# A change to a kernel

A Trainium2 kernel in raw Bass. Each change is traced through the code before it is run; then its result is given, and at the end why.

## The inputs

From the reference program:

~~~python
D_MODEL = 1024
BATCH = 1
SEQ = 1024
DEPTH = 1
CHUNK = 64
Q_BLOCK = 128
EPS = 1e-6
GLA_HEADS = 4
GLA_DK = 64
GLA_DV = 128
GLA_RANK = 16
GLA_TAU = 16.0
SB_HEADS = 8
SB_DH = 64
MEM_LEN = 256
MEM_HEADS = 4
MEM_DH = D_MODEL // MEM_HEADS
PEER_HEADS = 8
PEER_NKEYS = 128
PEER_N = PEER_NKEYS * PEER_NKEYS
PEER_DQ = 256
PEER_TOPK = 16
PEER_TOK_BLOCK = 128
GLA_QK = GLA_HEADS * GLA_DK
GLA_V = GLA_HEADS * GLA_DV
SB_W = SB_HEADS * SB_DH
MIX_W = GLA_V + SB_W
_SPLIT_SIZES = (GLA_QK, GLA_QK, GLA_V, GLA_V, GLA_RANK, SB_W, SB_W, SB_W)
IN_COLS = sum(_SPLIT_SIZES)
kernel_name = "hybrid_gla_stickbreak_peer_block"
_drawn_inputs = setup_inputs
def setup_inputs(seed: int = 0) -> dict:
    key = jax.random.key(seed)
    ks = jax.random.split(key, 24)
    nrm = jax.random.normal
    f32 = jnp.float32
    L, D = DEPTH, D_MODEL
    def gain(k, shape):
        return 1.0 + 0.02 * nrm(k, shape, f32)
    return {
        "x": nrm(ks[0], (BATCH, SEQ, D), f32),
        "mem": nrm(ks[1], (BATCH, MEM_LEN, D), f32),
        "g_mix": gain(ks[2], (L, D)),
        "w_in": nrm(ks[3], (L, D, IN_COLS), f32) * D ** -0.5,
        "w_alpha_up": nrm(ks[4], (L, GLA_RANK, GLA_QK), f32) * GLA_RANK ** -0.5,
        "b_alpha": 0.1 * nrm(ks[5], (L, GLA_QK), f32),
        "g_gla_out": gain(ks[6], (L, GLA_DV)),
        "w_out": nrm(ks[7], (L, MIX_W, D), f32) * MIX_W ** -0.5,
        "g_mem_q": gain(ks[8], (L, D)),
        "g_mem_kv": gain(ks[9], (L, D)),
        "w_mq": nrm(ks[10], (L, D, D), f32) * D ** -0.5,
        "w_mkv": nrm(ks[11], (L, D, 2 * D), f32) * D ** -0.5,
        "w_mo": nrm(ks[12], (L, D, D), f32) * D ** -0.5,
        "g_ffn": gain(ks[13], (L, D)),
        "w_pq": nrm(ks[14], (L, D, PEER_HEADS * PEER_DQ), f32) * D ** -0.5,
        "sub_keys": nrm(ks[15], (L, PEER_HEADS, 2, PEER_NKEYS, PEER_DQ // 2), f32) * (PEER_DQ // 2) ** -0.5,
        "peer_u": nrm(ks[16], (L, PEER_N, D), f32) * D ** -0.5,
        "peer_v": nrm(ks[17], (L, PEER_N, D), f32) * (PEER_HEADS * PEER_TOPK) ** -0.5,
        "g_final": gain(ks[18], (D,)),
    }
def setup_inputs(seed=0):
    import zlib
    import numpy as np
    out = dict(_drawn_inputs(seed))
    spreads = {}
    factors = {'g_mix': 2.894,
     'b_alpha': 3.241,
     'g_gla_out': 6.735,
     'g_mem_q': 8.0,
     'g_mem_kv': 8.0,
     'g_ffn': 64.0,
     'g_final': 8.446}
    for name, (base, spread) in spreads.items():
        noise = np.random.default_rng([zlib.crc32(name.encode()), seed]).standard_normal(out[name].shape)
        drawn = base * np.exp(spread * noise) if base else spread * noise
        out[name] = __import__('jax').numpy.asarray(drawn.astype(out[name].dtype))
    for name, factor in factors.items():
        out[name] = (out[name] * factor).astype(out[name].dtype)
    return out
~~~

## The kernel

This version passes the check below. Parts that the changes do not touch are left out, as marked.

~~~python
from contextlib import ExitStack
import concourse.bass as bass
from concourse import mybir
F32 = mybir.dt.float32
F32R = mybir.dt.float32r
U32 = mybir.dt.uint32
ALU = mybir.AluOpType
ACT = mybir.ActivationFunctionType
AX = mybir.AxisListType.X
ds = bass.ds
P = 128
SEQ = 1024
D = 1024
KT = D // P
NB = SEQ // P
HALF = 512
# ... lines 17 to 24 left out
PH, NKEYS, TOPK = 8, 128, 16
# ... lines 26 to 29 left out
class Chain:
    def __init__(self, eng, sem):
        self.eng, self.sem, self.n = eng, sem, 0
    def __call__(self, ins):
        self.n += 1
        ins.then_inc(self.sem, 1)
        self.eng.wait_ge(self.sem, self.n)
    def restart(self):
        self.eng.sem_clear(self.sem)
        self.n = 0
def wait_alone(co, eng, sem, value):
    eng.wait_ge(sem, value)
    eng.sem_inc(co.steps, 1)
# ... lines 43 to 61 left out
    def sb(self, name, shape, dt=F32, ctx=None):
        return (ctx or self.ctx).enter_context(self.nc.sbuf_tensor(name, shape, dt))
# ... lines 64 to 85 left out
def rstd_steps(link, nc, ms, v, t, y):
    for _ in range(2):
        link(nc.vector.tensor_tensor(t, y, y, ALU.mult))
        link(nc.vector.tensor_tensor(t, t, v, ALU.mult))
        link(nc.vector.tensor_scalar(t, t, -0.5, 1.5, ALU.mult, ALU.add))
        link(nc.vector.tensor_tensor(y, y, t, ALU.mult))
def norm_phase(co, name, tok, nb, gain, feat, rstd, loads=()):
    nc = co.nc
    sem = lambda n: co.sem(f"{name}_{n}")
    landed = [sem(f"landed{i}") for i in range(len(loads))]
    sums_a, var_ready, guess_ready, rstd_ready = sem("sums_a"), sem("var_ready"), sem("guess_ready"), sem("rstd_ready")
    scaled, turned, gained, hi_ready, act_done, done = (sem("scaled"), sem("turned"), sem("gained"), sem("hi_ready"),
                                                        sem("act_done"), sem("done"))
    parted = sem("parted")
    per = nb // max(1, len(loads))
    S = 2
    hi, lo = feat
    with ExitStack() as cx:
        ms = co.sb(f"{name}_ms", [P, nb], ctx=cx)
        var = co.sb(f"{name}_var", [P, nb], ctx=cx)
        tmp = co.sb(f"{name}_tmp", [P, nb], ctx=cx)
# ... lines 107 to 109 left out
        junk = [cx.enter_context(nc.psum_tensor(f"{name}_junk{j}", [P, D], F32)) for j in range(2)]
# ... lines 111 to 177 left out
    def __init__(self, co, name, ctx, n, per, piece, raw_slots=4, U=4):
        self.co, self.n, self.per, self.piece, self.R, self.U = co, n, per, piece, raw_slots, U
        sem = lambda what: co.nc.alloc_semaphore(name=f"{name}_{what}")
        self.landed = [sem(f"landed{j}") for j in range(raw_slots)]
        self.hi_ready, self.ready, self.used = sem("hi_ready"), sem("ready"), sem("used")
        self.raw = co.sb(f"{name}_raw", [P, raw_slots, KT * P], ctx=ctx)
        self.hi = co.sb(f"{name}_hi", [P, 2, KT * P], F32R, ctx=ctx)
        self.lo = co.sb(f"{name}_lo", [P, 2, KT * P], F32R, ctx=ctx)
        self.fetched = False
    def ahead(self):
        self.co.upcoming = self
# ... lines 189 to 198 left out
        U, R, n = self.U, self.R, self.n
# ... lines 200 to 268 left out
def token_gemm_phase(co, name, act_t, nb, w, evac, loads=(), beside=None):
# ... lines 270 to 277 left out
    with ExitStack() as cx:
        banks = [cx.enter_context(nc.psum_tensor(f"{name}_bank{j}", [P, HALF], F32)) for j in range(nb)]
# ... lines 280 to 330 left out
def decay_phase(co, act_t, w_alr, w_up, b_alpha, decay):
# ... lines 332 to 334 left out
    gate_ready, log_ready, reset_ready, done, act_done = (sem("gate_ready"), sem("log_ready"), sem("reset_ready"),
                                                         sem("done"), sem("act_done"))
    split = sem("split")
    with ExitStack() as cx:
# ... lines 339 to 342 left out
        gate = co.sb("decay_gate", [P, 2, SEQ], ctx=cx)
# ... lines 344 to 347 left out
        pr = cx.enter_context(nc.psum_tensor("decay_pr", [P, SEQ], F32))
        pg = cx.enter_context(nc.psum_tensor("decay_pg", [P, 2, SEQ], F32))
# ... lines 350 to 407 left out
def gla_phase(co, feat, tok, decay, act_t, w, out):
    nc = co.nc
    sem = lambda n: co.sem(f"gla_{n}")
    args, exps, operands, values = sem("args"), sem("exps"), sem("operands"), sem("values")
    scores, turned, turned_sb, masked = sem("scores"), sem("turned"), sem("turned_sb"), sem("masked")
    sums, state_ready, o_full, o_free = sem("sums"), sem("state_ready"), sem("o_full"), sem("o_free")
    done, act_done, consts = sem("done"), sem("act_done"), sem("consts")
# ... lines 415 to 418 left out
    with ExitStack() as cx:
# ... lines 420 to 433 left out
        ps = lambda n, shape: cx.enter_context(nc.psum_tensor(n, shape, F32))
# ... lines 435 to 610 left out
def gla_norm_phase(co, heads, tok, ms, gain, mix_t):
    nc = co.nc
    sem = lambda n: co.sem(f"glanorm_{n}")
    var_ready, guess_ready, gate_ready, scaled, turned, done, act_done, loaded, free = (
        sem("var_ready"), sem("guess_ready"), sem("gate_ready"), sem("scaled"), sem("turned"), sem("done"),
        sem("act_done"), sem("loaded"), sem("free"))
    hi_ready = sem("hi_ready")
    R = NB * GLA_HEADS
    with ExitStack() as cx:
        small = co.sb("glanorm_small", [P, 4, R], ctx=cx)
        g = co.sb("glanorm_gain", [P, 1], ctx=cx)
        pt = [cx.enter_context(nc.psum_tensor(f"glanorm_pt{j}", [P, GLA_HEADS, P], F32)) for j in range(2)]
        block = cx.enter_context(nc.Block())
        _, var, tmp, rstd = (small[:, j, :] for j in range(4))
        gate = tok[:, T_OG - 1, :, :]
# ... lines 626 to 632 left out
        def _(dve):
# ... lines 634 to 642 left out
            for b in range(NB):
                dve.wait_ge(gate_ready, b + 1)
                for h in range(GLA_HEADS):
                    oh = heads[:, 0, b, h * GLA_DV:(h + 1) * GLA_DV]
                    last = nc.vector.scalar_tensor_tensor(oh, oh, rstd[:, b * GLA_HEADS + h:b * GLA_HEADS + h + 1],
# ... lines 648 to 654 left out
        def _(pe):
            for b in range(NB):
# ... lines 657 to 659 left out
                for h in range(GLA_HEADS):
                    last = nc.tensor.transpose(pt[b % 2][:, h, :], heads[:, 0, b, h * P:(h + 1) * P], co.ident[:, :])
                last.then_inc(turned, 1)
        @block.scalar
        def _(act):
# ... lines 665 to 672 left out
            for b in range(NB):
                act.wait_ge(turned, b + 1)
                nc.scalar.activation(mix_t[0][:, 0:GLA_HEADS, b * P:(b + 1) * P], pt[b % 2][:, :, :], ACT.Copy,
                                     scale=g[:, 0:1]).then_inc(hi_ready, 1)
    co.end_phase()
def stick_phase(co, feat, tok, spare, mix_t, negtri, negone):
# ... lines 679 to 683 left out
    q_ready, k_ready, v_ready, act_done, hi_ready = sem("q_ready"), sem("k_ready"), sem("v_ready"), sem("act_done"), sem("hi_ready")
# ... lines 685 to 687 left out
    S = 4
    rounds = [[(1, j)] for j in range(2 * QB - 1, QB - 1, -1)] + [[(1, j), (0, j)] for j in range(QB - 1, -1, -1)]
    work = [(h, th, j, max(0, j - QB * th) * P) for r in rounds for th, j in r for h in range(2)]
    before = [max([n for n in range(m) if work[n][:2] == w[:2]], default=m - 2) for m, w in enumerate(work)]
# ... lines 692 to 695 left out
    ended = [w[:2] for w in work if w[2] == 0]
# ... lines 697 to 700 left out
    with ExitStack() as cx:
# ... lines 702 to 710 left out
        pz = [cx.enter_context(nc.psum_tensor(f"stick_pz{j}", [P, HALF], F32)) for j in range(S)]
        po = [[cx.enter_context(nc.psum_tensor(f"stick_po{h}{j}", [P, HALF], F32)) for j in range(NH)] for h in range(2)]
        block = cx.enter_context(nc.Block())
        @block.gpsimd
        def _(pool):
            co.clear_stale(pool)
            pool.sem_inc(carry_ready, C)
            with pool.Fori(0, SB_HEADS // 2) as pr:
# ... lines 719 to 723 left out
                for m in range(N + 2):
                    if m < N:
# ... lines 726 to 730 left out
                        if carries[m]:
# ... lines 732 to 737 left out
                            if c1 < HALF:
                                pool.wait_ge(carry_ready, sum(adds) * pr + (upto(adds, before[m]) + C))
                                ins = pool.tensor_tensor(new[:, c1:], old[:, c1:], sps[:, s, c1:], ALU.add)
# ... lines 741 to 747 left out
        def _(act):
# ... lines 749 to 751 left out
            nc.scalar.activation(tri[:, :], negtri[:, :], ACT.Copy).then_inc(tri_ready, 1)
            def queries(pr):
                nc.scalar.activation(qp[:, :], feat[:, ds(pr, 1), :].rearrange("p o t -> p (o t)"), ACT.Copy,
                                     scale=SB_DH ** -0.5).then_inc(q_ready, 1)
            queries(0)
            with act.Fori(0, SB_HEADS // 2) as pr:
                link.restart()
                for m in range(N + 2):
                    if m < N:
# ... lines 761 to 765 left out
                        nc.scalar.activation(t[:, s, c0:], t[:, s, c0:], ACT.Ln, bias=1.0).then_inc(logs, 1)
# ... lines 767 to 769 left out
                    if m >= 2:
# ... lines 771 to 774 left out
                        nc.scalar.activation(aw[:, s, c0:], pz[s][:, c0:], ACT.Exp).then_inc(a_ready, 1)
        @block.vector
        def _(dve):
            dve.sem_inc(sp_ready, S)
            dve.sem_inc(split, S)
            dve.sem_inc(o_free, 2 * NH)
# ... lines 781 to 784 left out
            with dve.Fori(0, SB_HEADS // 2) as pr:
                for m in range(N + 5):
# ... lines 787 to 789 left out
                    if m < N:
# ... lines 791 to 795 left out
                        nc.vector.scalar_tensor_tensor(sps[:, s, c0:], pz[s][:, c0:], 0.0, t[:, s, c0:],
                                                       ALU.max, ALU.add).then_inc(sp_ready, 1)
# ... lines 798 to 805 left out
                    if 0 <= n < N and last_of[n]:
                        h, th, _, _ = work[n]
                        rows = slice(h * SB_DH, (h + 1) * SB_DH)
                        dve.wait_ge(pv_done, N * pr + (n + 1 + S))
                        hi, lo = (m[rows, ds(GLA_HEADS + pr, 1), th * HALF:(th + 1) * HALF].rearrange("p o t -> p (o t)")
                                  for m in mix_t)
                        nc.vector.tensor_copy(hi, po[h][th][rows, :]).then_inc(hi_ready, 1)
                        dve.wait_ge(hi_ready, 2 * NH * pr + (ended.index((h, th)) + 1))
                        low(nc, lo, po[h][th][rows, :], hi).then_inc(o_free, 1)
        @block.tensor
        def _(pe):
            pe.sem_inc(r_full, S)
            pe.sem_inc(pv_done, S)
            pe.sem_inc(z_full, 1)
            pe.wait_ge(tri_ready, 1)
            with pe.Fori(0, SB_HEADS // 2) as pr:
                wait_alone(co, pe, q_ready, pr + 1)
                wait_alone(co, pe, k_ready, pr + 1)
                for m in range(N + 4):
                    if m < N:
                        h, th, j, c0 = work[m]
                        rows = slice(h * SB_DH, (h + 1) * SB_DH)
                        wait_alone(co, pe, a_ready, N * pr + (m - S + 1 + S))
                        nc.tensor.matmul(pz[m % S][:, c0:], kp[rows, j * P:(j + 1) * P],
                                         qp[rows, th * HALF + c0:(th + 1) * HALF], start=True, stop=False,
                                         skip_group_check=True).then_inc(z_full, 1)
                    n = m - 2
                    if 0 <= n < N:
# ... lines 834 to 838 left out
                        nc.tensor.matmul(pz[s][:, c0:], tri[:, :], sp_lo[:, s, c0:], start=False, stop=False,
                                         skip_group_check=True)
                        last = nc.tensor.matmul(pz[s][:, c0:], tri[:, :], sp_hi[:, s, c0:], start=False,
                                                stop=(c1 == HALF), skip_group_check=True)
                        if c1 < HALF:
                            pe.wait_ge(carry_ready, sum(adds) * pr + (upto(adds, before[n]) + C))
                            last = nc.tensor.matmul(pz[s][:, c1:], negone[:, :], carry[:, h, th, (k + 1) % 2, c1:],
                                                    start=False, stop=True, skip_group_check=True)
                        last.then_inc(r_full, 1)
# ... lines 848 to 850 left out
                    if 0 <= n < N:
                        h, th, j, c0 = work[n]
                        rows = slice(h * SB_DH, (h + 1) * SB_DH)
                        first = j == QB * th + QB - 1
                        if first:
                            wait_alone(co, pe, o_free, 2 * NH * pr + (ended.index((h, th)) + 1))
# ... lines 857 to 860 left out
                        nc.tensor.matmul(po[h][th][rows, c0:], vp[:, j, rows], aw[:, n % S, c0:], start=first,
                                         stop=(j == 0), skip_group_check=True).then_inc(pv_done, 1)
    co.end_phase()
def memory_attention_phase(co, q_t, k_t, v, out_t):
# ... lines 865 to 868 left out
    done = sem("done")
    scale = MEM_DH ** -0.5
    HD = MEM_DH // P
    with ExitStack() as cx:
# ... lines 873 to 876 left out
        ps = [cx.enter_context(nc.psum_tensor(f"mem_ps{j}", [P, MEM_HEADS, MEM], F32)) for j in range(2)]
        pt = cx.enter_context(nc.psum_tensor("mem_pt", [P, MEM_HEADS * MB, P], F32))
        po = cx.enter_context(nc.psum_tensor("mem_po", [P, KT, P], F32))
# ... lines 880 to 890 left out
        def _(act):
            def queries(b, s):
                act.wait_ge(s_full, b + 1)
                nc.scalar.activation(qb[:, s, :, :], q_t[:, :, ds(b * P, P)], ACT.Copy).then_inc(q_ready, 1)
            def exps(b, s):
                act.wait_ge(max_ready, b + 1)
                for h in range(MEM_HEADS):
                    nc.scalar.activation(pr[:, s, h, :], ps[s][:, h, :], ACT.Exp, bias=stat[:, s, 1, h:h + 1],
                                         scale=scale, accum_out=stat[:, s, 2, h:h + 1]).then_inc(probs, 1)
            def body(b, s, more):
                act.wait_ge(turned, b + 1)
                nc.scalar.activation(prt[:, :, :], pt[:, :, :], ACT.Copy).then_inc(turned_sb, 1)
                if more:
                    queries(b + 2, s)
                    exps(b + 2, s)
# ... lines 906 to 911 left out
        def _(pe):
            pe.sem_inc(s_full, 2)
            def attend(b, s):
                pe.wait_ge(q_ready, b + 1)
                for h in range(MEM_HEADS):
                    for k in range(HD):
                        last = nc.tensor.matmul(ps[s][:, h, :], qb[:, s, HD * h + k, :], k_t[:, HD * h + k, :],
                                                start=(k == 0), stop=(k == HD - 1))
                last.then_inc(s_full, 1)
            def body(b, s, more):
                pe.wait_ge(normed, b + 1)
                for h in range(MEM_HEADS):
                    for m in range(MB):
                        last = nc.tensor.transpose(pt[:, MB * h + m, :], pr[:, s, h, m * P:(m + 1) * P], co.ident[:, :])
                last.then_inc(turned, 1)
                if more:
                    attend(b + 2, s)
                pe.wait_ge(turned_sb, b + 1)
                pe.wait_ge(o_taken, b + 1)
                for h in range(MEM_HEADS):
                    for k in range(HD):
                        f = HD * h + k
                        for m in range(MB):
                            last = nc.tensor.matmul(po[:, f, :], v[:, m, f * P:(f + 1) * P], prt[:, MB * h + m, :],
                                                    start=(m == 0), stop=(m == MB - 1))
                last.then_inc(o_full, 1)
# ... lines 938 to 944 left out
        def _(dve):
            link = Chain(dve, done)
            dve.sem_inc(o_taken, 1)
            def maxima(b, s):
# ... lines 949 to 951 left out
                nc.vector.tensor_scalar(neg, mx, -scale, None, ALU.mult).then_inc(max_ready, 1)
            def norms(b, s):
# ... lines 954 to 956 left out
                nc.vector.tensor_tensor(pr[:, s, :, :], pr[:, s, :, :],
                                        inv.unsqueeze(2).broadcast_to([P, MEM_HEADS, MEM]), ALU.mult).then_inc(normed, 1)
            def body(b, s, more):
                link.restart()
                if more:
                    maxima(b + 2, s)
                dve.wait_ge(o_full, b + 1)
                hi, lo = (o[:, :, ds(b * P, P)] for o in out_t)
                link(nc.vector.tensor_copy(hi, po[:, :, :]))
                low(nc, lo, po[:, :, :], hi).then_inc(o_taken, 1)
                if more:
                    norms(b + 2, s)
# ... lines 969 to 973 left out
def key_scores_phase(co, act_t, w, sub_keys, scores):
    nc = co.nc
    sem = lambda n: co.sem(f"keys_{n}")
    NT = 2 * PH
    w.begin()
    U = w.U
    q_full = w.used
    keys_landed, q_sb, s_full, s_taken = (sem(n) for n in ("keys_landed", "q_sb", "s_full", "s_taken"))
    S = 2
    xh, xl = act_t
    with ExitStack() as cx:
        sk = co.sb("keys_sk", [P, NT, P], ctx=cx)
        qt = co.sb("keys_qt", [P, S, SEQ], ctx=cx)
        pq = [cx.enter_context(nc.psum_tensor(f"keys_pq{j}", [P, SEQ], F32)) for j in range(S)]
        pss = [cx.enter_context(nc.psum_tensor(f"keys_ps{j}", [P, NB, P], F32)) for j in range(S)]
        block = cx.enter_context(nc.Block())
# ... lines 990 to 996 left out
        def _(pe):
            pe.sem_inc(s_full, S)
            pe.sem_inc(q_full, S)
            def project(n, j):
                pe.wait_ge(w.ready, n + 1)
                pe.wait_ge(q_sb, n + 1)
                for h in range(SEQ // HALF):
                    cols = slice(h * HALF, (h + 1) * HALF)
                    for k in range(KT):
                        last = product(nc, pq[j % S][:, cols], w.operand(j, slice(k * P, (k + 1) * P)),
                                       (xh[:, k, cols], xl[:, k, cols]), k == 0, k == KT - 1)
                last.then_inc(q_full, 1)
            def products(n, j):
                pe.wait_ge(q_sb, n + (1 + S))
                pe.wait_ge(s_taken, n + 1)
                for b in range(NB):
                    last = nc.tensor.matmul(pss[j % S][:, b, :], qt[:, j % S, b * P:(b + 1) * P],
                                            sk[:, ds(n, 1), :].rearrange("p o c -> p (o c)"), start=True, stop=True)
                last.then_inc(s_full, 1)
            pe.wait_ge(keys_landed, 16)
            ahead(pe, NT, U, project, products)
        def two_ahead(eng, split, take):
            split(0, 0)
            ahead(eng, NT - U, U, lambda n, j: split(n + 1, (j + 1) % U), take)
            split(NT - U + 1, 1)
            for j in range(U):
                if j + 2 < U:
                    split(NT - U + j + 2, j + 2)
                take(NT - U + j, j)
        @block.scalar
        def _(act):
            act.sem_inc(q_sb, S)
            def take(n, j):
                act.wait_ge(q_full, n + (1 + S))
                act.wait_ge(s_full, n + 1)
                nc.scalar.activation(qt[:, j % S, :], pq[j % S][:, :], ACT.Copy).then_inc(q_sb, 1)
            two_ahead(act, lambda n, j: w.highs(act, n, j), take)
        @block.vector
        def _(dve):
            dve.sem_inc(s_taken, S)
            def take(n, j):
                dve.wait_ge(s_full, n + (1 + S))
                nc.vector.tensor_copy(scores[:, :, ds(n, 1), :].rearrange("p b o c -> p (b o) c"),
                                      pss[j % S][:, :, :]).then_inc(s_taken, 1)
            two_ahead(dve, lambda n, j: w.lows(dve, n, j), take)
    co.end_phase()
def expert_phase(co, scores, rstd, uv, g_ffn, g_final, out):
# ... lines 1044 to 1058 stand in the diff
        rows = [ring[:, j, :] for j in range(ROWS)]
# ... lines 1060 to 1098 stand in the diff
            sp.dma_start(gl[:, :], g_final.broadcast_to([P, D])).then_inc(gains_landed, 16)
            sp.sem_inc(stored, 16)
            with sp.Fori(0, NB) as b:
                wait_alone(co, sp, out_ready, b + 1)
                sp.dma_start(out[ds(b, 1)].rearrange("o p d -> p (o d)"), ob[:, :]).then_inc(stored, 16)
                wait_alone(co, sp, stored, 16 * b + 32)
        @block.gpsimd
        def _(pool):
# ... lines 1107 to 1242 stand in the diff
        co = Core(nc, ctx)
        co.steps = ctx.enter_context(nc.semaphore("steps"))
        co.ident = co.sb("ident", [P, P])
        co.H = co.sb("H", [P, NB, D])
        gains = co.sb("gains", [P, 4, KT])
        rstd = co.sb("rstd", [P, NB])
        def halves(name, width, cx):
            return [co.sb(f"{name}_{part}", [P, KT, width], F32R, ctx=cx) for part in ("hi", "lo")]
        mix = ctx.enter_context(ExitStack())
        negtri, negone = co.sb("negtri", [P, P], ctx=mix), co.sb("negone", [P, P], ctx=mix)
        prep = ctx.enter_context(nc.semaphore("prep"))
        gl = ctx.enter_context(nc.semaphore("gl"))
        with nc.Block() as block:
            @block.gpsimd
            def _(pool):
                pool.memset(co.ident[:, :], 0.0).then_inc(prep, 1)
                pool.memset(negone[:, :], -1.0).then_inc(prep, 1)
                pool.memset(negtri[:, :], -1.0).then_inc(prep, 1)
                pool.wait_ge(prep, 3)
                pool.affine_select(out=negtri[:, :], in_=negtri[:, :], compare_op=ALU.is_ge, fill=0.0,
                                   base=0, pattern=[[-1, P]], channel_multiplier=1).then_inc(prep, 1)
                pool.affine_select(out=co.ident[:, :], in_=co.ident[:, :], compare_op=ALU.not_equal, fill=1.0,
                                   base=0, pattern=[[-1, P]], channel_multiplier=1).then_inc(prep, 1)
            @block.sync
            def _(sp):
                sp.dma_start(gains[:, :, :], a['gains'][:, :, :]).then_inc(gl, 16)
                sp.wait_ge(gl, 16)
        xv = a['x'].rearrange("(b p) d -> p b d", p=P)
        loads = [(co.H[:, 2 * j:2 * j + 2, :], xv[:, 2 * j:2 * j + 2, :]) for j in range(4)]
        def pieces(name, n, per, src, cx, **kw):
            return Weights(co, name, cx, n, per, lambda m: src[ds(m, 1)].rearrange("o p c -> p (o c)"), **kw)
        HS = SEQ // HALF
        with mix:
            x_t = halves("x_t", SEQ, mix)
            with ExitStack() as cx:
                heads = co.sb("heads", [P, 1, NB, HALF], ctx=cx)
                def keep(dst):
                    return lambda c, b, bank: nc.vector.tensor_copy(dst[:, ds(c, 1), b, :].rearrange("p o c -> p (o c)"),
                                                                    bank[:, :])
                with ExitStack() as gl:
                    feat = co.sb("feat", [P, F_QS, SEQ], ctx=gl)
                    with ExitStack() as wx:
                        w_values = pieces("values_w", 4, NB, a['w_tok'][0:4], wx).ahead()
                        norm_phase(co, "mixnorm", co.H, NB, gains[:, 0, :], x_t, rstd[:, :], loads=loads)
                        w_feat = pieces("feat_w", F_QS, HS, a['w_feat'][0:F_QS], wx, raw_slots=2).ahead()
                        token_gemm_phase(co, "glavalues", x_t, NB, w_values, keep(heads))
# ... lines 1289 to 1292 left out
                    gla_phase(co, feat, heads, decay, x_t, w_stick, co.H)
                tok = co.sb("tok", [P, NTOK - 1, NB, HALF], ctx=cx)
                with ExitStack() as nrm:
                    sq = co.sb("heads_sq", [P, NB, HALF], ctx=nrm)
                    ms = co.sb("heads_ms", [P, NB * GLA_HEADS], ctx=nrm)
                    def squares(link):
                        o = heads[:, 0, :, :]
                        link(nc.vector.tensor_tensor(sq[:, :, :], o, o, ALU.mult))
                        link(nc.vector.tensor_reduce(ms[:, :], sq[:, :, :].rearrange("p b (h e) -> p (b h) e", e=GLA_DV),
                                                     AX, ALU.add))
                    token_gemm_phase(co, "mixtok", x_t, NB, pieces("tok_w", 4 * (NTOK - 1), NB, a['w_tok'][4:4 * NTOK], nrm),
                                     keep(tok), beside=squares)
                    gla_norm_phase(co, heads, tok, ms[:, :], a['g_gla'], x_t)
                stick_phase(co, co.H, tok, heads[:, 0, :, :], x_t, negtri, negone)
            def add(c, b, bank):
                h = co.H[:, b, ds(c * HALF, HALF)]
                return nc.vector.tensor_tensor(h, h, bank[:, :], ALU.add)
# ... lines 1310 to 1386 left out
~~~

## The check

Each version is built for the chip and then run in the instruction-level simulator with its race detector on. The run must end, and the outputs must be finite and agree with the reference within bounds. A version can fail by a data race, a semaphore race, a deadlock, NaN or inf, wrong values, a read of memory that it has not written, or a refusal by the build. The simulator fills memory that was never written with NaN and refuses most reads of bytes that still belong to an earlier tile.

## Change 1, to the kernel above

~~~diff
--- before.py
+++ after.py
@@ -1044,15 +1044,17 @@
     nc = co.nc
     sem = lambda n: co.sem(f"expert_{n}")
     G = NB * PH
-    ROWS = PB = 8
+    ROWS = 8
     DG = 4
+    Q = 4
+    AHEAD = 2
     E = 2 * D
     landed = [sem(f"landed{j}") for j in range(ROWS)]
     (gains_landed, iota_ready, s_ready, best_ready, exp_ready, index_ready, gate_ready, dots, diag_ready, row_used,
-     acc_taken, var_ready, guess_ready, out_ready, stored, done, act_done, dot_done) = (
+     acc_taken, var_ready, guess_ready, out_ready, stored, done, act_done, end_done) = (
         sem(n) for n in ("gains_landed", "iota_ready", "s_ready", "best_ready", "exp_ready", "index_ready", "gate_ready",
                          "dots", "diag_ready", "row_used", "acc_taken", "var_ready", "guess_ready", "out_ready",
-                         "stored", "done", "act_done", "dot_done"))
+                         "stored", "done", "act_done", "end_done"))
     with ExitStack() as cx:
         sb = lambda n, shape, dt=F32: co.sb(f"expert_{n}", shape, dt, ctx=cx)
         ring = sb("rows", [P, ROWS, E])
@@ -1060,39 +1062,35 @@
         gf, gl = sb("gffn", [P, D]), sb("gfinal", [P, D])
         xn, hb, ob = sb("xn", [P, D]), sb("hb", [P, D]), sb("ob", [P, D])
         s_in = sb("s_in", [P, 2, 2, NKEYS])
-        s_rest = sb("s_rest", [P, NKEYS])
+        s_rest = sb("s_rest", [P, 2, NKEYS])
         top = sb("top", [P, 2, TOPK])
         top_i = sb("top_i", [P, 2, TOPK], U32)
         top_f = sb("top_f", [P, 2, TOPK])
         cand = sb("cand", [P, TOPK, TOPK])
         cand_rest = sb("cand_rest", [P, TOPK, TOPK])
-        best = sb("best", [P, 2, TOPK])
+        best = sb("best", [P, Q, TOPK])
         best_j = sb("best_j", [P, TOPK], U32)
         pos = sb("pos", [P, 2, TOPK], U32)
         pos_f = sb("pos_f", [P, 2, TOPK])
         iota = sb("iota", [P, TOPK])
         hot = sb("hot", [P, 2, TOPK, TOPK])
         picked = sb("picked", [P, 2, TOPK])
-        index = sb("index", [P, 2, TOPK], U32)
-        gate = sb("gate", [P, 2, TOPK])
-        small = sb("small", [P, 6])
+        index = sb("index", [P, Q, TOPK], U32)
+        gate = sb("gate", [P, Q, TOPK])
+        small = sb("small", [P, 3, Q])
         small2 = sb("small2", [P, 4])
         dot = sb("dot", [P, 2, TOPK])
         wt = sb("wt", [P, 2, 2, TOPK])
         dg = sb("dg", [P, DG, P])
         acc = cx.enter_context(nc.psum_tensor("expert_acc", [P, D], F32))
-        junk = cx.enter_context(nc.psum_tensor("expert_junk", [P, D], F32))
+        junk = [cx.enter_context(nc.psum_tensor(f"expert_junk{j}", [P, D], F32)) for j in range(2)]
         block = cx.enter_context(nc.Block())
         groups = scores.rearrange("p b (h c) n -> p (b h) (c n)", c=2)
-        def over_groups(eng, group, before=None, after=None):
-            with eng.Fori(0, NB) as b:
-                if before:
-                    before(b)
-                with eng.Fori(0, PH // 2) as i:
-                    for s in range(2):
-                        group(PH * b + 2 * i + s, s)
-                if after:
-                    after(b)
+        def over_blocks(eng, body):
+            body(0, False, False)
+            with eng.Fori(1, NB - 1) as b:
+                body(b, True, False)
+            body(NB - 1, True, True)
         @block.sync
         def _(sp):
             sp.dma_start(gf[:, :], g_ffn.broadcast_to([P, D])).then_inc(gains_landed, 16)
@@ -1107,136 +1105,232 @@
             co.clear_stale(pool)
             pool.iota(iota[:, :], pattern=[[1, TOPK]], base=0, channel_multiplier=0,
                       allow_small_or_imprecise_dtypes=True).then_inc(iota_ready, 1)
-            def group(g, s):
+            def group(g, q):
                 wait_alone(co, pool, index_ready, g + 1)
                 for r in range(TOPK):
                     wait_alone(co, pool, row_used, TOPK * g + r + 1)
                     pool.indirect_dma_start(
                         out=rows[r % ROWS], out_offset=None, in_=uv,
-                        in_offset=bass.IndirectOffsetOnAxis(ap=index[:, s, r:r + 1], axis=0),
+                        in_offset=bass.IndirectOffsetOnAxis(ap=index[:, q, r:r + 1], axis=0),
                         bounds_check=NKEYS * NKEYS - 1, oob_is_err=False).then_inc(landed[r % ROWS], 16)
-            over_groups(pool, group)
+            def body(b, more, last):
+                for h in range(PH):
+                    group(PH * b + h, h % Q)
+            over_blocks(pool, body)
         @block.vector
         def _(dve):
-            link = Chain(dve, done)
             LOWEST = -3.0e38
-            def top16(value, index_out, values, rest, flat=lambda x: x):
-                for e in range(2):
-                    part = slice(8 * e, 8 * e + 8)
-                    src = values if e == 0 else rest
-                    link(nc.vector.max(value[:, part], src))
-                    link(nc.vector.max_index(index_out[:, part], value[:, part], src))
-                    if e == 0:
-                        link(nc.vector.match_replace(rest, value[:, part], src, LOWEST))
-            def select(g, s):
-                link.restart()
+            count = [0]
+            def put(ins):
+                count[0] += 1
+                ins.then_inc(done, 1)
+                return count[0]
+            def have(n):
+                dve.wait_ge(done, n)
+            def restart():
+                have(count[0])
+                dve.sem_clear(done)
+                count[0] = 0
+            flat = lambda x: x[:, :, :].rearrange("p a b -> p (a b)")
+            def select(g, q, i2):
+                S = [s_in[:, i2, c, :] for c in range(2)]
+                R = [s_rest[:, c, :] for c in range(2)]
+                lo, hi = slice(0, 8), slice(8, 16)
                 wait_alone(co, dve, s_ready, g + 1)
+                m = [put(nc.vector.max(top[:, c, lo], S[c])) for c in range(2)]
+                yield
                 for c in range(2):
-                    top16(top[:, c, :], top_i[:, c, :], s_in[:, s, c, :], s_rest[:, :])
-                link(nc.vector.tensor_copy(top_f[:, :, :], top_i[:, :, :]))
-                link(nc.vector.tensor_tensor(cand[:, :, :], top[:, 0, :].unsqueeze(2).broadcast_to([P, TOPK, TOPK]),
-                                             top[:, 1, :].unsqueeze(1).broadcast_to([P, TOPK, TOPK]), ALU.add))
-                flat = lambda x: x[:, :, :].rearrange("p a b -> p (a b)")
-                top16(best[:, s, :], best_j[:, :], flat(cand), flat(cand_rest))
-                link(nc.vector.tensor_scalar(small[:, s:s + 1], best[:, s, 0:1], -1.0, None, ALU.mult))
+                    have(m[c])
+                    put(nc.vector.max_index(top_i[:, c, lo], top[:, c, lo], S[c]))
+                yield
+                r = [put(nc.vector.match_replace(R[c], top[:, c, lo], S[c], LOWEST)) for c in range(2)]
+                yield
+                for c in range(2):
+                    have(r[c])
+                    m[c] = put(nc.vector.max(top[:, c, hi], R[c]))
+                yield
+                for c in range(2):
+                    have(m[c])
+                    i = put(nc.vector.max_index(top_i[:, c, hi], top[:, c, hi], R[c]))
+                yield
+                n = put(nc.vector.tensor_tensor(cand[:, :, :], top[:, 0, :].unsqueeze(2).broadcast_to([P, TOPK, TOPK]),
+                                                top[:, 1, :].unsqueeze(1).broadcast_to([P, TOPK, TOPK]), ALU.add))
+                have(i)
+                put(nc.vector.tensor_copy(top_f[:, :, :], top_i[:, :, :]))
+                yield
+                have(n)
+                n = put(nc.vector.max(best[:, q, lo], flat(cand)))
+                yield
+                have(n)
+                put(nc.vector.max_index(best_j[:, lo], best[:, q, lo], flat(cand)))
+                n = put(nc.vector.match_replace(flat(cand_rest), best[:, q, lo], flat(cand), LOWEST))
+                yield
+                have(n)
+                n = put(nc.vector.max(best[:, q, hi], flat(cand_rest)))
+                put(nc.vector.tensor_scalar(small[:, 0, q:q + 1], best[:, q, 0:1], -1.0, None, ALU.mult))
+                yield
+                have(n)
+                n = put(nc.vector.max_index(best_j[:, hi], best[:, q, hi], flat(cand_rest)))
+                yield
+                have(n)
                 dve.sem_inc(best_ready, 1)
-                link(nc.vector.tensor_scalar(pos[:, 0, :], best_j[:, :], 4, None, ALU.logical_shift_right))
-                link(nc.vector.tensor_scalar(pos[:, 1, :], best_j[:, :], TOPK - 1, None, ALU.bitwise_and))
-                link(nc.vector.tensor_copy(pos_f[:, :, :], pos[:, :, :]))
+                put(nc.vector.tensor_scalar(pos[:, 0, :], best_j[:, :], 4, None, ALU.logical_shift_right))
+                n = put(nc.vector.tensor_scalar(pos[:, 1, :], best_j[:, :], TOPK - 1, None, ALU.bitwise_and))
+                yield
+                have(n)
+                n = put(nc.vector.tensor_copy(pos_f[:, :, :], pos[:, :, :]))
+                yield
+                have(n)
                 for c in range(2):
-                    link(nc.vector.tensor_tensor(hot[:, c, :, :], pos_f[:, c, :].unsqueeze(2).broadcast_to([P, TOPK, TOPK]),
-                                                 iota[:, :].unsqueeze(1).broadcast_to([P, TOPK, TOPK]), ALU.is_equal))
-                    link(nc.vector.tensor_tensor(hot[:, c, :, :], hot[:, c, :, :],
-                                                 top_f[:, c, :].unsqueeze(1).broadcast_to([P, TOPK, TOPK]), ALU.mult))
-                link(nc.vector.tensor_reduce(picked[:, :, :], hot[:, :, :, :], AX, ALU.add))
-                link(nc.vector.scalar_tensor_tensor(index[:, s, :], picked[:, 0, :], float(NKEYS), picked[:, 1, :],
-                                                    ALU.mult, ALU.add))
+                    n = put(nc.vector.tensor_tensor(hot[:, c, :, :],
+                                                    pos_f[:, c, :].unsqueeze(2).broadcast_to([P, TOPK, TOPK]),
+                                                    iota[:, :].unsqueeze(1).broadcast_to([P, TOPK, TOPK]), ALU.is_equal))
+                yield
+                for c in range(2):
+                    have(n - 1 + c)
+                    m[c] = put(nc.vector.tensor_tensor(hot[:, c, :, :], hot[:, c, :, :],
+                                                       top_f[:, c, :].unsqueeze(1).broadcast_to([P, TOPK, TOPK]), ALU.mult))
+                yield
+                have(m[1])
+                n = put(nc.vector.tensor_reduce(picked[:, :, :], hot[:, :, :, :], AX, ALU.add))
+                have(n)
+                n = put(nc.vector.scalar_tensor_tensor(index[:, q, :], picked[:, 0, :], float(NKEYS), picked[:, 1, :],
+                                                       ALU.mult, ALU.add))
+                yield
+                have(n)
                 dve.sem_inc(index_ready, 1)
-                dve.wait_ge(exp_ready, g + 1)
-                link(nc.vector.reciprocal(small[:, 4 + s:5 + s], small[:, 2 + s:3 + s]))
-                link(nc.vector.tensor_scalar(gate[:, s, :], best[:, s, :], small[:, 4 + s:5 + s], None, ALU.mult))
-                dve.sem_inc(gate_ready, 1)
-            def group(g, s):
-                select(g + 1, 1 - s)
-                for r in range(TOPK):
-                    dve.wait_ge(landed[r % ROWS], 16 * (TOPK // ROWS * g + r // ROWS + 1))
-                    link(nc.vector.tensor_tensor_reduce(junk[:, :], rows[r % ROWS][:, 0:D], xn[:, :], 1.0, 0.0,
-                                                        ALU.mult, ALU.add, dot[:, s, r:r + 1]))
-                    dve.sem_inc(dots, 1)
-            def before(b):
-                link.restart()
-                dve.wait_ge(gains_landed, 32)
-                link(nc.vector.scalar_tensor_tensor(xn[:, :], co.H[:, ds(b, 1), :].rearrange("p o d -> p (o d)"),
-                                                    rstd[:, ds(b, 1)], gf[:, :], ALU.mult, ALU.mult))
-            def after(b):
-                link.restart()
+                wait_alone(co, dve, exp_ready, g + 1)
+                n = put(nc.vector.reciprocal(small[:, 2, q:q + 1], small[:, 1, q:q + 1]))
+                have(n)
+                nc.vector.tensor_scalar(gate[:, q, :], best[:, q, :], small[:, 2, q:q + 1], None, ALU.mult)\
+                    .then_inc(gate_ready, 1)
+                yield
+            def finish(b):
+                ms, var, tmp, y = (small2[:, j:j + 1] for j in range(4))
                 dve.wait_ge(row_used, TOPK * PH * (b + 1) + ROWS)
-                link(nc.vector.tensor_copy(hb[:, :], acc[:, :]))
-                dve.sem_inc(acc_taken, 1)
-                ms, var, tmp, y = (small2[:, j:j + 1] for j in range(4))
-                link(nc.vector.tensor_tensor_reduce(junk[:, :], hb[:, :], hb[:, :], 1.0, 0.0, ALU.mult, ALU.add, ms))
+                nc.vector.tensor_copy(hb[:, :], acc[:, :]).then_inc(acc_taken, 1)
+                yield
+                yield
+                dve.wait_ge(acc_taken, b + 1)
+                n = put(nc.vector.tensor_tensor_reduce(ob[:, :], hb[:, :], hb[:, :], 1.0, 0.0, ALU.mult, ALU.add, ms))
+                yield
+                have(n)
                 nc.vector.tensor_scalar(var, ms, 1.0 / D, EPS, ALU.mult, ALU.add).then_inc(var_ready, 1)
+                yield
+                yield
+                yield
                 dve.wait_ge(guess_ready, b + 1)
-                rstd_steps(link, nc, ms, var, tmp, y)
-                dve.wait_ge(stored, 16 * b + 16)
+                for _ in range(2):
+                    n = put(nc.vector.tensor_tensor(tmp, y, y, ALU.mult))
+                    have(n)
+                    n = put(nc.vector.tensor_tensor(tmp, tmp, var, ALU.mult))
+                    have(n)
+                    yield
+                    n = put(nc.vector.tensor_scalar(tmp, tmp, -0.5, 1.5, ALU.mult, ALU.add))
+                    have(n)
+                    n = put(nc.vector.tensor_tensor(y, y, tmp, ALU.mult))
+                    have(n)
+                    yield
                 nc.vector.scalar_tensor_tensor(ob[:, :], hb[:, :], y, gl[:, :], ALU.mult, ALU.mult).then_inc(out_ready, 1)
-            dve.sem_inc(acc_taken, 1)
+                yield
+            def body(b, more, last):
+                have(count[0])
+                if more:
+                    dve.wait_ge(dots, TOPK * PH * b)
+                else:
+                    dve.wait_ge(gains_landed, 32)
+                n = put(nc.vector.scalar_tensor_tensor(xn[:, :], co.H[:, ds(b, 1), :].rearrange("p o d -> p (o d)"),
+                                                       rstd[:, ds(b, 1)], gf[:, :], ALU.mult, ALU.mult))
+                have(n)
+                for h in range(PH):
+                    g = PH * b + h
+                    restart()
+                    chosen = None if last and h >= PH - AHEAD else select(g + AHEAD, (h + AHEAD) % Q, h % 2)
+                    ended = None
+                    for r in range(TOPK):
+                        if more or h or r >= 2:
+                            wait_alone(co, dve, dots, TOPK * g + (r - 1))
+                        dve.wait_ge(landed[r % ROWS], 16 * (TOPK // ROWS * g + r // ROWS + 1))
+                        nc.vector.tensor_tensor_reduce(junk[r % 2][:, :], rows[r % ROWS][:, 0:D], xn[:, :], 1.0, 0.0,
+                                                       ALU.mult, ALU.add, dot[:, h % 2, r:r + 1]).then_inc(dots, 1)
+                        if chosen:
+                            next(chosen)
+                        if more and h == 0:
+                            if r == 1:
+                                dve.wait_ge(stored, 16 * b)
+                                ended = finish(b - 1)
+                            elif r > 1:
+                                next(ended, None)
             dve.wait_ge(iota_ready, 1)
-            select(0, 0)
-            over_groups(dve, group, before, after)
+            for g in range(AHEAD):
+                for _ in select(g, g, g):
+                    pass
+                restart()
+            over_blocks(dve, body)
+            for _ in finish(NB - 1):
+                pass
         @block.scalar
         def _(act):
             link = Chain(act, act_done)
             def scores_in(g, s):
                 nc.scalar.activation(s_in[:, s, :, :].rearrange("p c n -> p (c n)"),
-                                     groups[:, ds(g % G, 1), :].rearrange("p o n -> p (o n)"), ACT.Copy).then_inc(s_ready, 1)
-            def exps(g, s):
+                                     groups[:, ds(g, 1), :].rearrange("p o n -> p (o n)"), ACT.Copy).then_inc(s_ready, 1)
+            def exps(g, q):
                 act.wait_ge(best_ready, g + 1)
-                link(nc.scalar.activation(best[:, s, :], best[:, s, :], ACT.Exp, bias=small[:, s:s + 1],
-                                          accum_out=small[:, 2 + s:3 + s]))
-                act.sem_inc(exp_ready, 1)
-            def group(g, s):
-                link.restart()
-                act.wait_ge(index_ready, g + 1)
-                scores_in(g + 2, s)
-                exps(g + 1, 1 - s)
-                act.wait_ge(gate_ready, g + 1)
-                for r in range(TOPK):
-                    act.wait_ge(dots, TOPK * g + r + 1)
-                    link(nc.scalar.activation(wt[:, s, 0, r:r + 1], dot[:, s, r:r + 1], ACT.Gelu))
-                    link(nc.scalar.activation(wt[:, s, 1, r:r + 1], wt[:, s, 0, r:r + 1], ACT.Copy,
-                                              scale=gate[:, s, r:r + 1]))
-                    act.wait_ge(row_used, TOPK * g + r + 1 + ROWS - DG)
-                    nc.scalar.activation(dg[:, r % DG, :], co.ident[:, :], ACT.Copy,
-                                         scale=wt[:, s, 1, r:r + 1]).then_inc(diag_ready, 1)
-            def after(b):
+                nc.scalar.activation(best[:, q, :], best[:, q, :], ACT.Exp, bias=small[:, 0, q:q + 1],
+                                     accum_out=small[:, 1, q:q + 1]).then_inc(exp_ready, 1)
+            def finish(b):
                 act.preload_act_table_set(LN_EXP)
-                link.restart()
                 act.wait_ge(var_ready, b + 1)
                 link(nc.scalar.activation(small2[:, 2:3], small2[:, 1:2], ACT.Ln))
                 nc.scalar.activation(small2[:, 3:4], small2[:, 2:3], ACT.Exp, scale=-0.5).then_inc(guess_ready, 1)
+            def body(b, more, last):
+                for h in range(PH):
+                    g, q, s = PH * b + h, h % Q, h % 2
+                    link.restart()
+                    act.wait_ge(gate_ready, g + 1)
+                    for r in range(TOPK):
+                        if r == 2 and not (last and h >= PH - AHEAD - 1):
+                            act.wait_ge(index_ready, g + AHEAD)
+                            scores_in(g + AHEAD + 1, (h + AHEAD + 1) % 2)
+                        if r == 12 and not (last and h >= PH - AHEAD):
+                            exps(g + AHEAD, (h + AHEAD) % Q)
+                        if r == 7 and h == 0 and more:
+                            finish(b - 1)
+                        act.wait_ge(dots, TOPK * g + r + 1)
+                        link(nc.scalar.activation(wt[:, s, 0, r:r + 1], dot[:, s, r:r + 1], ACT.Gelu))
+                        link(nc.scalar.activation(wt[:, s, 1, r:r + 1], wt[:, s, 0, r:r + 1], ACT.Copy,
+                                                  scale=gate[:, q, r:r + 1]))
+                        act.wait_ge(row_used, TOPK * g + r + 1 + ROWS - DG)
+                        nc.scalar.activation(dg[:, r % DG, :], co.ident[:, :], ACT.Copy,
+                                             scale=wt[:, s, 1, r:r + 1]).then_inc(diag_ready, 1)
             scores_in(0, 0)
             scores_in(1, 1)
             exps(0, 0)
-            over_groups(act, group, None, after)
+            act.wait_ge(index_ready, 1)
+            scores_in(2, 0)
+            exps(1, 1)
+            over_blocks(act, body)
+            finish(NB - 1)
         @block.tensor
         def _(pe):
             pe.sem_inc(row_used, ROWS)
-            def before(b):
-                pe.wait_ge(acc_taken, b + 1)
+            def body(b, more, last):
+                if more:
+                    pe.wait_ge(acc_taken, b)
                 for h in range(2):
                     nc.tensor.matmul(acc[:, h * HALF:(h + 1) * HALF], co.ident[:, :],
                                      co.H[:, ds(b, 1), h * HALF:(h + 1) * HALF].rearrange("p o d -> p (o d)"),
                                      start=True, stop=False, skip_group_check=True)
-            def group(g, s):
-                for r in range(TOPK):
-                    pe.wait_ge(diag_ready, TOPK * g + r + 1)
-                    for h in range(2):
-                        last = nc.tensor.matmul(acc[:, h * HALF:(h + 1) * HALF], dg[:, r % DG, :],
-                                                rows[r % ROWS][:, D + h * HALF:D + (h + 1) * HALF],
-                                                start=False, stop=False, skip_group_check=True)
-                    last.then_inc(row_used, 1)
-            over_groups(pe, group, before)
+                for g in range(PH):
+                    for r in range(TOPK):
+                        pe.wait_ge(diag_ready, TOPK * PH * b + (TOPK * g + r + 1))
+                        for h in range(2):
+                            last_mm = nc.tensor.matmul(acc[:, h * HALF:(h + 1) * HALF], dg[:, r % DG, :],
+                                                       rows[r % ROWS][:, D + h * HALF:D + (h + 1) * HALF],
+                                                       start=False, stop=False, skip_group_check=True)
+                        last_mm.then_inc(row_used, 1)
+            over_blocks(pe, body)
     co.end_phase()
 def program(nc, a, out):
     with ExitStack() as ctx:
~~~

### Trace

1. Hunks in order.
 - Setup: `ROWS = 8`, new `Q = 4` and `AHEAD = 2`; `dot_done` becomes `end_done`.
 - Buffers: `s_rest` gets 2 parts; `best`, `index`, `gate` get 4 slots; `small` becomes [P,3,4]; `junk` becomes two PSUM tensors.
 - `over_groups` becomes `over_blocks`: block 0, a Fori over 1..6, block 7.
 - Pool: eight groups per block, index slot `h % Q`.
 - DVE: `put`/`have`/`restart` on `done`; `select` and `finish` become generators run between dot products; the norm of block b-1 runs inside block b; `ob` receives the elementwise product of the sum of squares.
 - ACT: scores three groups ahead, exps two ahead, `finish(b - 1)` at r == 7. PE: `acc_taken` waited only if `more`.

2. Space. `acc` is 4096 bytes, two banks, and each `junk` is two more: 6 of 8 banks. SBUF grows by 512 + 3*128 bytes plus `small` going from 24 to 48, under 1 KiB. The total needs left-out lines.

3. Does `select` finish in 16 `next` calls? Its yields follow: max; max_index; replace; high max; high index; cand/top_f; best low; best_j low; best high; best_j high; pos; pos_f; equality; product; index; gate. That is 16, so r = 0..15 runs everything and no `StopIteration` arises.

4. RAW inside `select`. `have(m[c])` precedes each use of a maximum, and `have(r[c])` each use of `R[c]`. `cand` reads both halves of `top`, after `have(m[1])` in segment 5. `top_f` waits on `i`, the last high index. Segment 11's `have(n)` names best_j high, issued after the `small` write, so `best_ready` covers both. In segment 14, `n` belongs to c = 1 and `n - 1` to c = 0, put in one segment, so `have(n - 1 + c)` is exact even with `finish` puts interleaved. `have(m[1])` covers both products before the reduce.

5. Do traced counts hold around the Fori? Each group starts with `restart()`. Block 0's h = 7 leaves count K, all from `select`. The Fori body's h = 7 leaves the same K, since `finish` ran in h = 0. The opening `have(count[0])` therefore fits the first entry, the back edge and block 7. The clear follows `have(count[0])` on the only engine using `done`, which closes the semaphore question.

6. Slots. At group g, `select(g+2)` writes slot (g+2)%4, last held by g-2. Index reads by the gathers of g-2 ended before DVE passed `landed` for g-2. `best` and `small` were read by exps(g-2), whose `exp_ready` was waited for. `gate` slot g-2 was read by ACT; segment 16 waits for `exp_ready` g+3, raised at r == 12 of ACT group g, after linked group g-2. For `s_in`, `scores_in(g+3)` takes parity h+1, which held g+1, and `index_ready >= g+2` proves that select's reads of it ended.

7. `junk`: before row r, DVE waits `dots >= 16g + r - 1`, so row r-2, same tensor, is complete. The first two rows of all need none. `dot[:, h%2]` is reused two groups on; `landed` for row r implies PE's use of the row eight earlier, hence ACT past group g-2. `xn` is rewritten after `dots >= 128b`, all its readers.

8. Deadlock in the prologue? ACT gives scores 0, 1, exps(0), then waits `index_ready >= 1`. DVE raises that before waiting `exp_ready >= 1`. Then scores 2 and exps(1) follow, meeting `select(1)`. In group 0, segment 1 wants `s_ready >= 3`, given. At DVE r = 15, segment 16 wants `exp_ready` 3; ACT reaches r == 12 with dots already issued and `best_ready` raised at r = 10. At the end, scores stop at g = 60+3 = 63 and exps at 61+2 = 63.

9. Deadlock at a block boundary, b = 1? DVE r = 2 waits `row_used >= 136`, 8 initial plus 128 rows. PE earns them from block 0 and then stops at `acc_taken >= 1`; the copy raises it. The sum of squares comes at r = 4, `var` at r = 5. ACT's `finish` at r == 7 takes `var_ready >= 1`; it got there with diag 6 needing only PE row 2. DVE asks `guess_ready` at r = 8, whose row 8 needs only PE row 0. No cycle. `finish` needs 11 yields and r = 2..15 gives 14.

10. `small2`: ACT writes y after `var_ready` of this block, behind the previous block's y reader on DVE's strict FIFO. `tmp` and `var` updates were waited for through `have`, and the Ln reader of `var` through `guess_ready`.

11. `ob`: who still reads it when `finish` writes? Sync reads it with `sp.dma_start(out[ds(b, 1)]..., ob[:, :])`. `stored` starts at 16. At b = 1, `wait_ge(stored, 16)` passes with no earlier store. At b = 4, 64 means stores 0, 1, 2 landed, so `finish(3)` may write. At b = 7, 112 = 16 + 6*16 means stores 0..5 landed, so `finish(6)` may write. Those close.

12. The eighth `finish` is called elsewhere: `for _ in finish(NB - 1): pass`. No `stored` wait stands before it, and none inside `finish`. The removed `after(b)` had `dve.wait_ge(stored, 16 * b + 16)` before its `ob` write, which for b = 7 is 128, store 6 included. Now the highest DVE wait is 112. The final call executes `tensor_tensor_reduce(ob[:, :], hb[:, :], hb[:, :], ...)` and later the `scalar_tensor_tensor` into `ob`.

13. Could another wait imply store 6? The final call waits `row_used >= 1032`, `acc_taken >= 8`, `done` and `guess_ready >= 8`. These come from PE, DVE and ACT, none of which waits on `stored`. Store 6's completion goes to sync, which raises only `co.steps` and then waits for `out_ready >= 8`; that comes after the offending write. Starting the store proves nothing about its read being finished: the Trainium skill's page on DMA says the full completion increment is the ordering a kernel author has. About seven groups usually pass in between, but elapsed time is no edge.

14. Weighing. Data, slot reuse and progress hold in the traced steps. The one open place is the final `finish(7)` writing `ob` with store 6's DMA read unordered against it. It is missing on every schedule, though the values would likely come out right. The forecast is a data race on `ob`, reported near the end of the run.

Verdict before the run: it fails with a data race (chance of passing: 17 in 100).

### Result

The version failed with a data race.

~~~text
RaceCondition: Single-core race (core 0)
WRITE(expert_ob) without proper synchronization with prior op READ(expert_ob) that updates expert_stored to 128, but this WRITE only waited on expert_stored >= 112 since its last clear or decrement (32 increments before that are not counted). The prior op is SDMA packets on HWDGE queue of SP (qSPDynamicHW) engines 0,1,2,3,4,5,6,7,8,9,10,11,12,13,14,15 (#103 on engine 0).
Prior Instruction I-7527 :  SP DMACopy out=[dt.float32@out_0_set:R[SP_tmp_7525][[1024, 128], [1, 1024]], R64[SP_bcreg1_lo:SP_bcreg1_hi]] in=[dt.float32@expert_ob_set:[[1024, 128], [1, 1024]], R64[SP_bcreg1_lo:SP_bcreg1_hi]] queue=qSPDynamicHW mode=Copy oob_is_err=True cce_op=AluOpType.bypass single_packet=False ant_dge_precooked=True  update:S[expert_stored]+=16
Current Instruction I-13166 : DVE TENSOR_TENSOR_REDUCE wait:S[expert_acc_taken]>=8 out=[dt.float32@expert_ob_set:[[1024, 128], [1, 1024]], dt.float32@expert_small2_set:[[4, 128], [1, 1]]] in=[dt.float32@expert_hb_set:[[1024, 128], [1, 1024]], dt.float32@expert_hb_set:[[1024, 128], [1, 1024]], 0, 1] isa_opcode=174 verify=True op_name=TENSOR_TENSOR_REDUCE rd1_en=True subdim=0 shape=CustomDveShape.TTSS imm2=0.0 row=1 perf_max=0 stateful=False 
~~~

## Trying a fix

Steps 12 and 13 found it: I-7527, the SP read of `expert_ob` that takes `expert_stored` to 128, is store 6; I-13166 is `finish(NB - 1)`'s TENSOR_TENSOR_REDUCE, covered only to 112. A repair can supply 16 * NB = 128 before that call.

~~~diff
--- before.py
+++ after.py
@@ -1268,4 +1268,5 @@
                 restart()
             over_blocks(dve, body)
+            dve.wait_ge(stored, 16 * NB)
             for _ in finish(NB - 1):
                 pass
~~~

The initial 16 plus stores 0 to 6 make 128, so the wait orders both final writes of `ob` after store 6's read. Store 6 needs only `out_ready` 7, raised within block 7, so no cycle arises; store 7 comes after the wait. The remaining risk is a fault hidden behind this one in the last `finish`, or in the compared values. The other printed `finish` call already has its wait, and earlier blocks ran the same steps cleanly. Chance of passing: 90 in 100.

The patched version passed the check.

The patched version passed, which confirms 128 as the missing count; it was not run on a chip. The patch cures the fault. Placed before the call, the wait also holds the copy of `acc` into `hb`, so that copy can no longer overlap store 6. "Store 6 needs only `out_ready` 7" is false: sync also waits for store 5 through `wait_alone(co, sp, stored, 16 * b + 32)`, and still no cycle arises.

## Why change 1 failed

A compute engine may write a buffer that a DMA reads only after something shows that read finished, such as a wait that counts the DMA's full completion increment, either its own wait or one that its other waits place before the write; the check applies this to the last writer of `ob` as to the others. Before the change, the sum of squares wrote `junk`, and one wait in `after(b)` stood in front of the only write of `ob` for every block. The change attached it to the call inside the block loop and left the call after the loop without it.

On a chip the hazard is real: the Trainium skill's page on DMA gives only the full completion increment as proof that a transfer is over. A late store 6 would send overwritten bytes to block 6's output. Several groups of work usually lie between, so corruption would likely be rare; not run.

The trace in hindsight. The forecast was right. Step 12 decided it, with step 11 giving the counts and step 13 ruling out any other edge. Two details are false. Step 10 says that the update of `var` was waited for through `have`; that write raises `var_ready`, not `done`, and DVE's later read is ordered by ACT's wait on `var_ready` and then by `guess_ready`. Step 13 says that none of PE, DVE and ACT waits on `stored`; DVE does, but only up to 112, as step 12 says, so no edge for store 6 follows. Recounted and right: 16 yields in `select`, 11 in `finish` against 14 `next` calls, `row_used` 136 and 1032, last scores and exps both for group 63. The failing run got as far as the final `finish`, and the patched version, which adds only one wait, ran to the end, so the progress claims of steps 8 and 9 hold in the check. Step 2 left the SBUF total open because of left-out lines; the build accepted it.

To carry over. When a loop's tail work moves into a later iteration and the final one is called after the loop, check that the order which each wait at the in-loop call site gives the moved work, here the reuse of `ob` after the preceding store, is also given to the call outside the loop, with the count that the final round needs.
